# A change to a kernel

A Trainium2 kernel in Tile. Each change is traced through the code before it is run; then its result is given, and at the end why.

## The inputs

From the reference program:

~~~python
D_MODEL = 2048
BATCH = 1
SEQ = 256
DEPTH = 1
RET_H = 4
RET_DK = 256
RET_DV = 256
RET_W = RET_H * RET_DK
HG_H = 8
HG_DK = 128
HG_DV = 128
HG_W = HG_H * HG_DK
CHUNK = 128
IN_SIZES = [RET_W] * 4 + [HG_W] * 4 + [D_MODEL] * 2
IN_COLS = sum(IN_SIZES)
D_FF = 5632
CONV_W = 3
ROPE_BASE = 10000.0
NORM_EPS = 1e-6
HEAD_EPS = 1e-5
kernel_name = "hybrid_retention_hgrn2_convffn_adaln"
_drawn_inputs = setup_inputs
def setup_inputs(seed: int = 0) -> dict:
    key = jax.random.key(seed)
    ks = jax.random.split(key, 20)
    f32 = jnp.float32
    L = DEPTH
    nrm = lambda k, shape, scale: jax.random.normal(k, shape, f32) * scale
    x = nrm(ks[0], (BATCH, SEQ, D_MODEL), 1.0)
    c = nrm(ks[1], (BATCH, D_MODEL), 1.0)
    offset = jax.random.randint(ks[2], (BATCH, 1), 0, 1024, dtype=jnp.int32)
    positions = offset + jnp.arange(SEQ, dtype=jnp.int32)[None, :]
    return {
        "x": x,
        "c": c,
        "positions": positions,
        "w_ada": nrm(ks[3], (L, D_MODEL, 6 * D_MODEL), D_MODEL ** -0.5),
        "b_ada": nrm(ks[4], (L, 6 * D_MODEL), 0.01),
        "g_norm1": 1.0 + nrm(ks[5], (L, D_MODEL), 0.01),
        "w_in": nrm(ks[6], (L, D_MODEL, IN_COLS), D_MODEL ** -0.5),
        "w_ret_o": nrm(ks[7], (L, RET_H * RET_DV, D_MODEL), (RET_H * RET_DV) ** -0.5),
        "w_hg_o": nrm(ks[8], (L, HG_H * HG_DV, D_MODEL), (HG_H * HG_DV) ** -0.5),
        "w_out": nrm(ks[9], (L, D_MODEL, D_MODEL), D_MODEL ** -0.5),
        "hg_lb": nrm(ks[10], (L + 1, HG_W), 1.0),
        "g_norm2": 1.0 + nrm(ks[11], (L, D_MODEL), 0.01),
        "w_up": nrm(ks[12], (L, D_MODEL, 2 * D_FF), D_MODEL ** -0.5),
        "conv_w": nrm(ks[13], (L, CONV_W, 2 * D_FF), CONV_W ** -0.5),
        "conv_b": nrm(ks[14], (L, 2 * D_FF), 0.01),
        "w_down": nrm(ks[15], (L, D_FF, D_MODEL), D_FF ** -0.5),
        "g_final": 1.0 + nrm(ks[16], (D_MODEL,), 0.01),
    }
def setup_inputs(seed=0):
    import zlib
    import numpy as np
    out = dict(_drawn_inputs(seed))
    spreads = {}
    factors = {'b_ada': 3.334,
     'g_norm1': 8.0,
     'hg_lb': 3.11,
     'g_norm2': 8.0,
     'conv_b': 8.0,
     'g_final': 5.79}
    for name, (base, spread) in spreads.items():
        noise = np.random.default_rng([zlib.crc32(name.encode()), seed]).standard_normal(out[name].shape)
        drawn = base * np.exp(spread * noise) if base else spread * noise
        out[name] = __import__('jax').numpy.asarray(drawn.astype(out[name].dtype))
    for name, factor in factors.items():
        out[name] = (out[name] * factor).astype(out[name].dtype)
    return out
~~~

## The kernel

This version passes the check below. Parts that the changes do not touch are left out, as marked.

~~~python
import math
from collections import deque
from contextlib import ExitStack
import numpy as np
import concourse.bass as bass
import concourse.tile as tile
from concourse import mybir
from concourse._compat import with_exitstack
from concourse.masks import make_identity
F32 = mybir.dt.float32
F32R = mybir.dt.float32r
I32 = mybir.dt.int32
AF = mybir.ActivationFunctionType
ALU = mybir.AluOpType
P = 128
D = 2048
T = 256
NT = T // P
KT = D // P
RH, RD = 4, 256
HH, HD = 8, 128
W1 = 1024
FF = 5632
FT = FF // P
# ... lines 25 to 31 stand in the diff
ROWS = (C_HI, C_HI + G, C_RV, C_RV + G)
GW = 2 * G
LEVELS = (64, 32, 16, 8, 4, 2, 1)
TWO_PI = 2.0 * math.pi
def _two_pi_parts():
    a = np.float32(6.28125)
    b = np.float32(round((TWO_PI - float(a)) * 2**18) / 2**18)
    c = np.float32(TWO_PI - float(a) - float(b))
    return float(a), float(b), float(c)
class Kernel:
    def __init__(self, ctx, tc, a):
        self.tc, self.nc, self.a = tc, tc.nc, a
        self.consts = ctx.enter_context(tc.tile_pool(name="consts", bufs=1))
        self.wp = ctx.enter_context(tc.tile_pool(name="wp", bufs=1))
        self.sb = ctx.enter_context(tc.tile_pool(name="sb", bufs=1))
        self.ps = ctx.enter_context(tc.tile_pool(name="ps", bufs=1, space=bass.MemoryType.PSUM))
        self.back = [deque(), deque()]
        self.rate = [0.0, 0.0]
        self.credit = [0.0, 0.0]
        self.n = 0
    def blk(self, shape, dtype=F32, name="b"):
        self.n += 1
        return self.sb.tile(shape, dtype, name=f"{name}_{self.n}", tag="k4", bufs=27)
    def s2(self, shape, dtype=F32, name="m"):
        self.n += 1
# ... lines 57 to 72 stand in the diff
    def pace(self, q, us, steps):
        self.rate[q] = us / steps
        self.credit[q] = 0.0
    def turn(self, q):
        try:
            return next(self.back[q][0])
        except StopIteration:
            self.back[q].popleft()
            return 0.0
    def pump(self, part=1.0):
        for q in (1, 0):
            if not self.back[q]:
                self.credit[q] = 0.0
                continue
            self.credit[q] += self.rate[q] * part
            while self.back[q] and self.credit[q] > 0:
                self.credit[q] -= self.turn(q)
    def finish(self, *gens):
        for q in (1, 0):
            while any(g is b for b in self.back[q] for g in gens):
                self.turn(q)
    def load(self, src, m, w):
        self.n += 1
        raw = self.wp.tile([P, m, w], F32, name=f"raw_{self.n}", tag="raw", bufs=8)
        self.nc.sync.dma_start(out=raw, in_=src)
        return raw
    def split(self, raw, i, m):
        nc = self.nc
        w = raw.shape[2]
        self.n += 1
        wh = self.wp.tile([P, m, w], F32R, name=f"wh_{self.n}", tag="wh", bufs=4)
        wl = self.wp.tile([P, m, w], F32R, name=f"wl_{self.n}", tag="wl", bufs=4)
        nc.scalar.activation(wh, raw[:, i : i + m, :], AF.Copy)
        nc.vector.tensor_tensor(wl, raw[:, i : i + m, :], wh.bitcast(F32), ALU.subtract)
        return wh, wl
    def pieces(self, src, kts):
        for k in range(0, kts, 2):
            m = min(2, kts - k)
            raw = self.load(src[:, k : k + m, :], m, G)
            wh, wl = self.split(raw, 0, m)
            yield [(k + j, wh[:, j, :], wl[:, j, :]) for j in range(m)]
    def mm_rows(self, ps, act, wh, wl, first, last):
        nc = self.nc
# ... lines 116 to 148 stand in the diff
        make_identity(nc, self.ident)
        self.ones = c.tile([P, P], F32, name="ones")
        nc.vector.memset(self.ones, 1.0)
        self.eps1 = c.tile([P, 1], F32, name="eps1")
        nc.vector.memset(self.eps1, NORM_EPS)
        self.eps2 = c.tile([P, 1], F32, name="eps2")
        nc.vector.memset(self.eps2, HEAD_EPS)
        self.halfpi = c.tile([P, 1], F32, name="halfpi")
        nc.vector.memset(self.halfpi, math.pi / 2)
        self.sc = c.tile([P, D], F32, name="sc")
        for u in range(2):
            row = self.blk([1, GW], name="crow")
            nc.scalar.dma_start(out=row, in_=a["c"][:, u * GW : (u + 1) * GW])
            nc.scalar.activation(row, row, AF.Silu)
            nc.gpsimd.partition_broadcast(self.sc[:, u * GW : (u + 1) * GW], row)
    def small_loads(self):
        nc, a, c = self.nc, self.a, self.consts
        def ld(name, shape, dt=F32):
            t = c.tile(shape, dt, name=name)
            nc.gpsimd.dma_start(out=t, in_=a[name])
            return t
        self.badaT = ld("badaT", [P, 6, KT])
        self.gn1 = ld("gn1", [P, KT])
        self.gn2 = ld("gn2", [P, KT])
        self.gf = ld("gf", [P, KT])
# ... lines 174 to 177 left out
        self.convw = ld("convw", [P, 4, 2 * FT])
    def rstd(self, ss, n, eps, cols, name="rs"):
        nc = self.nc
        r = self.small([P, cols], name=name)
        nc.scalar.activation(r, ss, AF.Sqrt, bias=eps, scale=1.0 / n)
        nc.vector.reciprocal(r, r)
        return r
    def load_x(self):
        out = [self.blk([P, 4, T], name="xT") for _ in range(4)]
        for i in range(4):
            self.nc.sync.dma_start(out=out[i], in_=self.a["xT"][:, 4 * i : 4 * i + 4, :])
        return out
# ... lines 190 to 207 stand in the diff
        nc.vector.tensor_tensor(sq[0][:, :2, :], sq[0][:, :2, :], sq[0][:, 2:, :], ALU.add)
# ... lines 209 to 239 stand in the diff
    def trig(self):
        nc, c = self.nc, self.consts
        self.cos = c.tile([P, T], F32, name="cos")
        self.sin = c.tile([P, T], F32, name="sin")
        pos = self.s1([P, T], I32, name="pos")
        nc.gpsimd.dma_start(out=pos, in_=self.a["pos"].to_broadcast([P, T]))
        ang = self.s1([P, T], name="ang")
        n = self.s1([P, T], name="n")
        nc.vector.tensor_copy(ang, pos)
        nc.vector.tensor_scalar(ang, ang, self.freq, None, ALU.mult)
        magic = 12582912.0
        nc.vector.tensor_scalar(n, ang, 1.0 / TWO_PI, magic, ALU.mult, ALU.add)
        nc.vector.tensor_scalar(n, n, magic, None, ALU.subtract)
        yield 1.0
        for part in _two_pi_parts():
            nc.vector.scalar_tensor_tensor(ang, n, -part, ang, ALU.mult, ALU.add)
# ... lines 256 to 258 left out
        nc.scalar.activation(self.cos, n, AF.Sin, bias=self.halfpi, scale=-1.0)
        yield 1.3
    def lower_bound(self):
        nc, c = self.nc, self.consts
        self.lb = c.tile([P, HH], F32, name="lb")
        self.lb1 = c.tile([P, HH], F32, name="lb1")
        m = self.small([P, HH], name="lbm", bufs=1)
        e = self.small([P, 2, HH], name="lbe", bufs=1)
        nc.vector.tensor_tensor(m, self.lbT[:, 0, :], self.lbT[:, 1, :], ALU.max)
        for i in range(2):
            nc.vector.tensor_tensor(e[:, i, :], self.lbT[:, i, :], m, ALU.subtract)
        nc.scalar.activation(e, e, AF.Exp)
        nc.vector.tensor_tensor(m, e[:, 0, :], e[:, 1, :], ALU.add)
        nc.vector.reciprocal(m, m)
        nc.vector.tensor_tensor(self.lb, e[:, 0, :], m, ALU.mult)
        nc.vector.tensor_scalar(self.lb1, self.lb, -1.0, 1.0, ALU.mult, ALU.add)
        yield 1.0
    def to_T(self, src, b):
        ps = self.po()
        for j in range(2):
# ... lines 279 to 320 stand in the diff
        for h in range(4):
            nc.tensor.matmul(ps[:, h * P : (h + 1) * P], lhsT=ke[:, h, :], rhs=qe[:, h, :], start=True, stop=True)
        a01 = self.s2([P, 4, P], name="a01")
        nc.scalar.activation(a01, ps.rearrange("p (h t) -> p h t", h=4), AF.Copy)
        for c in range(2):
            ps = self.po()
            for h in range(4):
                nc.tensor.matmul(ps[:, h * P : (h + 1) * P], lhsT=k[:, h, c * P : (c + 1) * P], rhs=q[:, h, c * P : (c + 1) * P], start=True, stop=True)
            nc.vector.copy_predicated(at[:, :, c * P : (c + 1) * P], self.dmask[:, None, :].to_broadcast([P, 4, P]), ps.rearrange("p (h t) -> p h t", h=4))
            yield 0.7
        kt = self.blk([P, 4, T], name="kt")
        nc.gpsimd.memset(kt, 0.0)
        for lev, n in enumerate(LEVELS):
            def halves(z):
                return z.rearrange("p h (b n) -> p (h b) n", n=2 * n)
            bb, qq, kk, kd = halves(b), halves(q), halves(k), halves(kt)
            e = halves(self.blk([P, 4, T], name="e"))
# ... lines 338 to 346 stand in the diff
                nc.vector.tensor_tensor(kd[:, :, :n], e[:, :, :n], kk[:, :, :n], ALU.mult)
            yield 1.2
            ps = self.po()
            for h in range(4):
# ... lines 351 to 356 stand in the diff
            nc.vector.copy_predicated(dst, msk, ps.rearrange("p (h b n) -> p h b n", h=8, n=n))
            yield 0.7
        o = self.blk([P, NT, G], name="oh")
        for t in range(NT):
            ps = self.po()
            for h in range(4):
                cols = slice(h * P, (h + 1) * P)
                nc.tensor.matmul(ps[:, cols], lhsT=at[:, h, t * P : (t + 1) * P], rhs=v[:, t, cols], start=True, stop=t == 0)
                if t == 1:
                    nc.tensor.matmul(ps[:, cols], lhsT=a01[:, h, :], rhs=v[:, 0, cols], start=False, stop=True)
            ss = self.small([P, 4], name="ssh")
            sq = self.s2([P, P], name="sqh")
# ... lines 369 to 376 stand in the diff
        tmp = self.blk([P, 4, T], name="rtmp")
        cos, sin = (z[:, None, :].to_broadcast([P, 4, T]) for z in (self.cos, self.sin))
        nc.vector.tensor_tensor(tmp, src, sin, ALU.mult)
        yield 1.1
        nc.vector.tensor_tensor(src, src, cos, ALU.mult)
        yield 1.1
        s, t = (z.rearrange("p (h u) t -> p h u t", u=2) for z in (src, tmp))
# ... lines 384 to 390 stand in the diff
        qT, kT = rq, rk
        st = self.blk([P, 2, 3 * P], name="st")
        decay = self.blk([P, 2, 3 * P], name="decay")
        nc.gpsimd.dma_start(out=decay, in_=self.a["decay"][:, 2 * hb : 2 * hb + 2, :])
        for h in range(2):
            ps = self.po()
            for u in range(2):
                nc.tensor.matmul(ps[:, :T], lhsT=kT[:, 2 * h + u, :P], rhs=qT[:, 2 * h + u, :], start=u == 0, stop=u == 1)
            for u in range(2):
                nc.tensor.matmul(ps[:, T : 3 * P], lhsT=kT[:, 2 * h + u, P:], rhs=qT[:, 2 * h + u, P:], start=u == 0, stop=u == 1)
            nc.vector.tensor_tensor(st[:, h, :], ps[:, : 3 * P], decay[:, h, :], ALU.mult)
            yield 0.5
        o = self.blk([P, NT, G], name="or")
        for t in range(NT):
            ps = self.po()
            st6 = self.small([P, 2, 6], name="st6")
            mv = self.small([P, 2, 2], name="mv")
            for h in range(2):
                cols = slice(h * RD, (h + 1) * RD)
                if t == 0:
                    nc.tensor.matmul(ps[:, cols], lhsT=st[:, h, :P], rhs=v[:, 0, cols], start=True, stop=True)
                else:
                    nc.tensor.matmul(ps[:, cols], lhsT=st[:, h, P:T], rhs=v[:, 0, cols], start=True, stop=False)
                    nc.tensor.matmul(ps[:, cols], lhsT=st[:, h, T:], rhs=v[:, 1, cols], start=False, stop=True)
            for h in range(2):
                nc.vector.bn_stats(st6[:, h, :], ps[:, h * RD : (h + 1) * RD])
                nc.vector.bn_aggr(mv[:, h, :], st6[:, h, :])
            r = self.rstd(mv[:, :, 1], 1, self.eps2, 2, name="rsr")
            nb = self.small([P, 2], name="nb")
            nc.vector.scalar_tensor_tensor(nb, mv[:, :, 0], -1.0, r, ALU.mult, ALU.mult)
            for h in range(2):
                cols = slice(h * RD, (h + 1) * RD)
                nc.scalar.activation(o[:, t, cols], ps[:, cols], AF.Identity, bias=nb[:, h : h + 1], scale=r[:, h : h + 1])
# ... lines 424 to 438 stand in the diff
    def run(self):
        nc, a = self.nc, self.a
        c = self.consts
        self.gate = {}
        self.constants()
        self.norm_x()
        self.small_loads()
        s1 = c.tile([P, KT], F32, name="s1")
        t1 = c.tile([P, KT], F32, name="t1")
        self.sc2 = c.tile([P, KT], F32, name="sc2")
# ... lines 449 to 560 stand in the diff
        for i in range(FT // 2):
            if i % 2 == 0:
                gT.append(self.blk([P, 4, T], name="gT"))
            self.up_group(i, h2T, gT)
        h2T = None
        self.down(gT, x1, g2)
    def squares(self, x, sqs, add):
        for u in range(2):
            sq = self.s2([P, 2, T], name="sq")
            self.nc.scalar.activation(sq, x[:, 2 * u : 2 * u + 2, :], AF.Square)
            if add and sqs:
                self.nc.vector.tensor_tensor(sqs[0], sqs[0], sq, ALU.add)
            else:
                sqs.append(sq)
# ... lines 575 to 585 stand in the diff
            for kt, wh, wl in step:
                act = h2T[kt // 2][:, kt % 2, :]
                for j in range(4):
                    cs = slice(j * P, (j + 1) * P)
                    nc.tensor.matmul(ps[j], lhsT=wh[:, cs], rhs=act, start=kt == 0, stop=False)
                    nc.tensor.matmul(ps[j][:, :T], lhsT=wl[:, cs], rhs=act[:, :T], start=False, stop=kt == KT - 1)
            self.pump(len(step) / 2)
        us = []
        for j in range(4):
            ct = 2 * i + j if j < 2 else FT + 2 * i + j - 2
            y = self.s1([P, T], name="uy")
            u = self.s1([P, T], name="u")
            nc.scalar.activation(y, ps[j][:, T:], AF.Copy)
            nc.vector.tensor_tensor(y, y, ps[j][:, :T], ALU.add)
            w = [self.convw[:, n, ct : ct + 1] for n in range(4)]
            nc.scalar.activation(u, y, AF.Identity, bias=w[3], scale=w[2])
            nc.vector.scalar_tensor_tensor(u[:, 1:], y[:, : T - 1], w[1], u[:, 1:], ALU.mult, ALU.add)
            nc.vector.scalar_tensor_tensor(u[:, 2:], y[:, : T - 2], w[0], u[:, 2:], ALU.mult, ALU.add)
            if j < 2:
                nc.scalar.activation(u, u, AF.Silu)
            us.append(u)
        for j in range(2):
            kt = 2 * i + j
            nc.vector.tensor_tensor(gT[kt // 4][:, kt % 4, :], us[j], us[2 + j], ALU.mult)
    def down(self, gT, x1, g2):
# ... lines 611 to 635 stand in the diff
            if k % 4 == 3:
                nc.sync.dma_start(out=a["out"][:, k - 3 : k + 1, :], in_=x1[k // 4])
@with_exitstack
def layer_kernel(ctx: ExitStack, tc: tile.TileContext, aps):
    Kernel(ctx, tc, aps).run()
def _pack(w):
    k, n = w.shape
    return np.ascontiguousarray(w.reshape(k // P, P, n).transpose(1, 0, 2))
def _groups(w, starts):
    return np.stack([_pack(w[:, s : s + G]) for s in starts])
def _tables():
    t = np.arange(P)
    lmask = np.zeros((P, len(LEVELS), 64), np.int32)
    for i, n in enumerate(LEVELS):
        cols = t.reshape(-1, 2, n)[:, 1, :].reshape(-1)
        lmask[:, i, :] = (t[:, None] // (2 * n) == cols[None, :] // (2 * n)) & (t[:, None] % (2 * n) < n)
    dmask = np.eye(P, dtype=np.int32)
    gamma = np.float32(1.0) - np.exp2(np.float32(-5.0) - np.arange(RH, dtype=np.float32))
# ... lines 654 to 658 left out
    freq = np.float32(10000.0) ** (-np.arange(0, RD, 2, dtype=np.float32) / np.float32(RD))
    return {
        "lmask": lmask,
        "dmask": dmask,
        "decay": np.ascontiguousarray(decay, dtype=np.float32),
        "freq": np.ascontiguousarray(freq.astype(np.float32).reshape(P, 1)),
    }
def _arrays(x, c, positions, w_ada, b_ada, g_norm1, w_in, w_ret_o, w_hg_o, w_out, hg_lb, g_norm2, w_up, conv_w, conv_b, w_down, g_final):
    cols = lambda v: np.ascontiguousarray(v.reshape(-1, P).T)
    wada, win, wup = w_ada[0], w_in[0], w_up[0]
    out = {
        "xT": _pack(np.ascontiguousarray(x[0].T)),
        "c": c.reshape(1, D),
        "pos": positions.reshape(1, T),
        "badaT": np.ascontiguousarray(b_ada[0].reshape(6, KT, P).transpose(2, 0, 1)),
        "gn1": cols(g_norm1[0]),
        "gn2": cols(g_norm2[0]),
        "lbT": np.ascontiguousarray(hg_lb.reshape(2, HH, P).transpose(2, 0, 1)),
        "convw": np.ascontiguousarray(np.concatenate([conv_w[0], conv_b], axis=0).reshape(4, 2 * FT, P).transpose(2, 0, 1)),
        "gf": cols(g_final),
        "wb": _groups(win, [C_HG, C_HG + G, C_RG, C_RG + G]),
        "wab": _groups(win, [z + j * G for z in (C_GB, C_GA) for j in range(4)]),
        "whg": _groups(w_hg_o[0], [j * G for j in range(4)]),
        "wret": _groups(w_ret_o[0], [j * G for j in range(4)]),
        "wout": _groups(w_out[0], [j * G for j in range(4)]),
# ... lines 684 to 694 stand in the diff
    out["gate1"] = adaT[2]
    out["gate2"] = adaT[5]
    out.update(_tables())
    return out
def build(shapes):
    import concourse.bacc as bacc
    nc = bacc.Bacc("TRN2", target_bir_lowering=False, num_devices=1)
    aps = {}
    for name, (shape, dtype) in shapes.items():
        aps[name] = nc.dram_tensor(f"in_{name}", shape, mybir.dt.from_np(np.dtype(dtype)), kind="ExternalInput").ap()
    aps["out"] = nc.dram_tensor("out_0", (P, KT, T), F32, kind="ExternalOutput").ap()
# ... lines 706 to 708 left out
def kernel(**inputs):
    from concourse.bass_utils import run_bass_kernel_spmd
    arrays = _arrays(**{k: np.asarray(v) for k, v in inputs.items()})
    nc = build({k: (v.shape, v.dtype) for k, v in arrays.items()})
    r = run_bass_kernel_spmd(nc, [{f"in_{k}": v for k, v in arrays.items()}], core_ids=[0])
    return np.ascontiguousarray(np.asarray(r.results[0]["out_0"]).transpose(2, 1, 0)).reshape(1, T, D)
~~~

## The check

Each version is built for the chip and then run in the instruction-level simulator with its race detector on. The run must end, and the outputs must be finite and agree with the reference within bounds. A version can fail by a data race, a semaphore race, a deadlock, NaN or inf, wrong values, a read of memory that it has not written, or a refusal by the build. The simulator fills memory that was never written with NaN and refuses most reads of bytes that still belong to an earlier tile. Tile gives a tile its slot at its first write; tiles of one tag take their slots in the order in which the code first writes them, while other ready work may be reordered; a deadlock over slots is found when the kernel is built.

## Change 1, to the kernel above

~~~diff
--- before.py
+++ after.py
@@ -25,7 +25,10 @@
 G = 512
 NORM_EPS = 1e-6
 HEAD_EPS = 1e-5
-CHUNKS = (2, 2, 3, 4, 5)
+FIRST = 4
+RESIDENT = 2
+ADA_EVERY = 10.5
+LAG = 2
 C_RQ, C_RK, C_RV, C_RG, C_HQ, C_HF, C_HI, C_HG = (i * W1 for i in range(8))
 C_GA, C_GB = 8 * W1, 8 * W1 + D
 ATT = (C_HF, C_HF + G, C_HQ, C_HQ + G, C_HI, C_HI + G, C_RQ, C_RQ + G, C_RK, C_RK + G, C_RV, C_RV + G)
@@ -57,16 +60,25 @@
         return self.sb.tile(shape, dtype, name=f"{name}_{self.n}", tag="k2", bufs=5)
     def s1(self, shape, dtype=F32, name="h"):
         self.n += 1
-        return self.sb.tile(shape, dtype, name=f"{name}_{self.n}", tag="k1", bufs=8)
+        return self.sb.tile(shape, dtype, name=f"{name}_{self.n}", tag="k1", bufs=7)
     def small(self, shape, dtype=F32, name="s", bufs=4):
         self.n += 1
         return self.sb.tile(shape, dtype, name=f"{name}_{self.n}", tag=name, bufs=bufs)
     def pg(self):
         self.n += 1
-        return self.ps.tile([P, 2, G], F32, name=f"pg_{self.n}", tag="pg", bufs=2)
+        t = self.ps.tile([P, 2, G], F32, name=f"pg_{self.n}", tag="pg", bufs=2)
+        return [t[:, 0, :], t[:, 1, :], t]
     def po(self):
         self.n += 1
         return self.ps.tile([P, G], F32, name=f"po_{self.n}", tag="po", bufs=4)
+    def po2(self):
+        return [self.po(), self.po(), None]
+    def parts(self, ps, rows):
+        w = 1 if rows else 2
+        if ps[2] is not None:
+            z = ps[2]
+            return [(slice(0, 2 * w), z if rows else z.rearrange("p u (j t) -> p (u j) t", j=2))]
+        return [(slice(u * w, (u + 1) * w), ps[u].rearrange("p (j t) -> p j t", j=w)) for u in range(2)]
     def start(self, gen, q=0):
         self.back[q].append(gen)
         return gen
@@ -116,33 +128,39 @@
         for t in range(NT):
             hi = act[:, t * P : (t + 1) * P]
             lo = act[:, T + t * P : T + (t + 1) * P]
-            nc.tensor.matmul(ps[:, t, :], lhsT=hi, rhs=wh, start=first, stop=False)
-            nc.tensor.matmul(ps[:, t, :], lhsT=hi, rhs=wl, start=False, stop=False)
-            nc.tensor.matmul(ps[:, t, :], lhsT=lo, rhs=wh, start=False, stop=last)
+            nc.tensor.matmul(ps[t], lhsT=hi, rhs=wh, start=first, stop=False)
+            nc.tensor.matmul(ps[t], lhsT=hi, rhs=wl, start=False, stop=False)
+            nc.tensor.matmul(ps[t], lhsT=lo, rhs=wh, start=False, stop=last)
     def mm_cols(self, ps, act, wh, wl, first, last, tiles=range(4)):
         nc = self.nc
         hi, lo = act[:, :T], act[:, T:]
         for j in tiles:
             cs = slice(j * P, (j + 1) * P)
-            out = ps[:, j // 2, j % 2 * T : (j % 2 + 1) * T]
+            out = ps[j // 2][:, j % 2 * T : (j % 2 + 1) * T]
             nc.tensor.matmul(out, lhsT=wh[:, cs], rhs=hi, start=first and j % 2 == 0, stop=False, skip_group_check=True)
             nc.tensor.matmul(out, lhsT=wh[:, cs], rhs=lo, start=False, stop=False, skip_group_check=True)
             nc.tensor.matmul(out, lhsT=wl[:, cs], rhs=hi, start=False, stop=last, skip_group_check=True)
-    def group(self, mm, src, hT, kt0, kts):
-        ps = self.pg()
-        for step in self.pieces(src, kts):
+    def products(self, mm, ps, src, act, k0, kts, hold=0, first=True, last=True):
+        held = []
+        for step in self.pieces(src[:, k0 : k0 + kts, :], kts):
             for kt, wh, wl in step:
-                mm(ps, hT[(kt0 + kt) // 2][:, (kt0 + kt) % 2, :], wh, wl, kt == 0, kt == kts - 1)
+                if kt >= kts - hold:
+                    held.append((kt, wh, wl))
+                else:
+                    mm(ps, act(k0 + kt), wh, wl, first and kt == 0, last and kt == kts - 1)
             self.pump(len(step) / 2)
+        for j in range(4 if held else 0):
+            for kt, wh, wl in held:
+                self.mm_cols(ps, act(k0 + kt), wh, wl, kt == 0, kt == kts - 1, [j])
         return ps
-    def rows(self, *args):
-        return self.group(self.mm_rows, *args)
-    def cols(self, *args):
-        return self.group(self.mm_cols, *args).rearrange("p u (j t) -> p (u j) t", j=2)
+    def rows(self, src, act, k0=0, kts=KT, ps=None):
+        return self.parts(self.products(self.mm_rows, ps or self.pg(), src, act, k0, kts), True)
+    def cols(self, src, act, k0=0, kts=KT, ps=None, hold=0):
+        return self.parts(self.products(self.mm_cols, ps or self.pg(), src, act, k0, kts, hold), False)
     def put_split(self, dst, src):
         nc = self.nc
-        nc.scalar.activation(dst[:, :T], src, AF.Copy)
-        nc.vector.tensor_tensor(dst[:, T:], src, dst[:, :T].bitcast(F32), ALU.subtract)
+        nc.scalar.activation(dst[:, :, :T], src, AF.Copy)
+        nc.vector.tensor_tensor(dst[:, :, T:], src, dst[:, :, :T].bitcast(F32), ALU.subtract)
     def constants(self):
         nc, a, c = self.nc, self.a, self.consts
         self.ident = c.tile([P, P], F32, name="ident")
@@ -190,18 +208,16 @@
     def total(self, ps, parts):
         for i, z in enumerate(parts):
             self.nc.tensor.matmul(ps, lhsT=self.ones, rhs=z, start=i == 0, stop=i == len(parts) - 1)
-    def token_rstd(self, ps):
-        r = self.s1(list(ps.shape), name="tr")
+    def token_rstd(self, ps, r):
         self.nc.scalar.activation(r, ps, AF.Sqrt, bias=self.eps1, scale=1.0 / D)
         self.nc.vector.reciprocal(r, r)
-        return r
     def norm_x(self):
         nc = self.nc
-        self.xrT = self.load_x()
+        self.xT = self.load_x()
         sq = []
         for i in range(4):
             z = self.blk([P, 4, T], name="sq")
-            nc.scalar.activation(z, self.xrT[i], AF.Square)
+            nc.scalar.activation(z, self.xT[i], AF.Square)
             sq.append(z)
         for i in range(1, 4):
             nc.vector.tensor_tensor(sq[0], sq[0], sq[i], ALU.add)
@@ -209,31 +225,37 @@
         nc.vector.tensor_tensor(sq[0][:, 0, :], sq[0][:, 0, :], sq[0][:, 1, :], ALU.add)
         ps = self.po()[:, :T]
         self.total(ps, [sq[0][:, 0, :]])
-        r = self.token_rstd(ps)
-        for i in range(4):
-            nc.vector.tensor_tensor(self.xrT[i], self.xrT[i], r[:, None, :].to_broadcast([P, 4, T]), ALU.mult)
-    def ada_dot(self, src, dst):
+        self.rx = self.consts.tile([P, T], F32, name="rx")
+        self.token_rstd(ps, self.rx)
+    def modulated(self, dst, x, k, sc, sh, r):
+        nc = self.nc
+        kk = slice(k, k + 1)
+        h = self.s1([P, T], name="h")
+        nc.vector.scalar_tensor_tensor(h, x[k // 4][:, k % 4, :], sc[:, kk], r, ALU.mult, ALU.mult)
+        nc.scalar.activation(dst[:, :T], h, AF.Identity, bias=sh[:, kk])
+        nc.vector.scalar_tensor_tensor(dst[:, T:], h, sh[:, kk], dst[:, :T].bitcast(F32), ALU.add, ALU.subtract)
+    def ada_dot(self, src, bias, dst):
         nc = self.nc
         part = self.small([P, 2], name="dot")
         for u in range(2):
             raw = self.load(src[:, u * GW : (u + 1) * GW], 1, GW)
             nc.vector.scalar_tensor_tensor(raw[:, 0, :], raw[:, 0, :], 1.0, self.sc[:, u * GW : (u + 1) * GW], ALU.mult, ALU.mult, accum_out=part[:, u : u + 1])
-        nc.vector.tensor_tensor(dst, part[:, 0:1], part[:, 1:2], ALU.add)
+        nc.vector.scalar_tensor_tensor(dst, part[:, 0:1], bias, part[:, 1:2], ALU.add, ALU.add)
     def scale_shift(self, name, k, sc, sh, blk_sc, blk_sh, gn):
         nc = self.nc
         kk = slice(k, k + 1)
         for u, (z, b) in enumerate(((sc, blk_sc), (sh, blk_sh))):
-            self.ada_dot(self.a[name][k, u], z[:, kk])
-            nc.vector.tensor_tensor(z[:, kk], z[:, kk], self.badaT[:, b, kk], ALU.add)
-            yield 2.4
-        nc.vector.scalar_tensor_tensor(sc[:, kk], sc[:, kk], 1.0, gn[:, kk], ALU.add, ALU.mult)
+            self.ada_dot(self.a[name][k, u], self.badaT[:, b, kk], z[:, kk])
+            if u == 0:
+                nc.vector.scalar_tensor_tensor(sc[:, kk], sc[:, kk], 1.0, gn[:, kk], ALU.add, ALU.mult)
+            yield 2.35
     def gate_cols(self, name, block):
         gate = self.consts.tile([P, KT], F32, name=name)
         self.gate[name] = gate
         for k in range(KT):
-            self.ada_dot(self.a[name][k], gate[:, k : k + 1])
+            kk = slice(k, k + 1)
+            self.ada_dot(self.a[name][k], self.badaT[:, block, kk], gate[:, kk])
             yield 2.35
-        self.nc.vector.tensor_tensor(gate, gate, self.badaT[:, block, :], ALU.add)
     def ada2(self):
         for k in range(KT):
             yield from self.scale_shift("ada2", k, self.sc2, self.sh2, 4, 3, self.gn2)
@@ -279,42 +301,36 @@
             for t in range(NT):
                 self.nc.tensor.transpose(ps[:, (2 * j + t) * P : (2 * j + t + 1) * P], src[:, t, (b + j) * P : (b + j + 1) * P], self.ident)
         return ps.rearrange("p (j t) -> p j t", j=2)
-    def hgrn(self, hb, hf, hq, v):
+    def hgrn(self, hb, hf, hq, v, gates):
         nc = self.nc
         f = self.blk([P, 4, T], name="f")
+        k = self.blk([P, 4, T], name="k")
+        b = self.blk([P, 4, T], name="b")
         nc.scalar.activation(f, hf, AF.Sigmoid)
         for h in range(4):
-            g = 4 * hb + h
-            nc.vector.tensor_scalar(f[:, h, :], f[:, h, :], self.lb1[:, g : g + 1], self.lb[:, g : g + 1], ALU.mult, ALU.add)
-        yield 0.8
-        l0 = self.blk([P, 4, T], name="l0")
-        l1 = self.blk([P, 4, T], name="l1")
-        nc.vector.tensor_scalar(l0, f, 2.0**-62, None, ALU.max)
-        nc.vector.tensor_scalar(l1, f, 2.0**62, 1.0, ALU.mult, ALU.min)
-        nc.vector.tensor_scalar(l1, l1, 2.0**-64, None, ALU.max)
-        yield 1.8
-        nc.scalar.activation(l0, l0, AF.Ln)
-        nc.scalar.activation(l1, l1, AF.Ln)
-        k = f
-        nc.vector.tensor_scalar(k, f, -1.0, 1.0, ALU.mult, ALU.add)
-        nc.vector.tensor_tensor(l0, l0, l1, ALU.add)
-        yield 1.7
-        b = l1
+            g = slice(4 * hb + h, 4 * hb + h + 1)
+            nc.scalar.activation(f[:, h, :], f[:, h, :], AF.Identity, bias=self.lb[:, g], scale=self.lb1[:, g])
+        nc.scalar.activation(k, f, AF.Identity, bias=self.ones[:, 0:1], scale=-1.0)
+        nc.vector.tensor_scalar(f, f, 2.0**-116, None, ALU.max)
+        nc.scalar.activation(f, f, AF.Sqrt)
+        nc.scalar.activation(f, f, AF.Ln)
+        yield 0.6
         for h in range(4):
             for c in range(2):
                 x = slice(c * P, (c + 1) * P)
-                nc.vector.tensor_tensor_scan(b[:, h, x], self.ones, l0[:, h, x], 0.0, ALU.mult, ALU.add)
+                nc.vector.tensor_tensor_scan(b[:, h, x], self.ones, f[:, h, x], 0.0, ALU.mult, ALU.add)
             yield 0.7
+        f = None
         q = self.blk([P, 4, T], name="q")
         nc.scalar.activation(q, hq, AF.Silu)
         at = self.blk([P, 4, T], name="at")
         nc.gpsimd.memset(at, 0.0)
         ke = self.s2([P, 4, P], name="ke")
         qe = self.s2([P, 4, P], name="qe")
-        nc.scalar.activation(qe, b[:, :, P:], AF.Exp)
+        nc.scalar.activation(qe, b[:, :, P:], AF.Exp, scale=2.0)
         nc.vector.tensor_tensor(qe, qe, q[:, :, P:], ALU.mult)
         nc.vector.tensor_tensor(ke, b[:, :, P - 1 : P].to_broadcast([P, 4, P]), b[:, :, :P], ALU.subtract)
-        nc.scalar.activation(ke, ke, AF.Exp)
+        nc.scalar.activation(ke, ke, AF.Exp, scale=2.0)
         nc.vector.tensor_tensor(ke, ke, k[:, :, :P], ALU.mult)
         yield 1.8
         ps = self.po()
@@ -338,9 +354,9 @@
             nc.vector.tensor_tensor(e, bb, bb[:, :, n - 1 : n].to_broadcast([P, 2 * T // n, 2 * n]), ALU.subtract)
             eq = self.s2([P, 2 * T], name="eq")
             eqv = eq.rearrange("p (b n) -> p b n", n=n)
-            nc.scalar.activation(eqv, e[:, :, n:], AF.Exp)
+            nc.scalar.activation(eqv, e[:, :, n:], AF.Exp, scale=2.0)
             if n > 1:
-                nc.scalar.activation(e[:, :, :n], e[:, :, :n], AF.Exp, scale=-1.0)
+                nc.scalar.activation(e[:, :, :n], e[:, :, :n], AF.Exp, scale=-2.0)
             yield 1.1
             nc.vector.tensor_tensor(eqv, eqv, qq[:, :, n:], ALU.mult)
             if n > 1:
@@ -351,6 +367,12 @@
                 for c in range(2):
                     j = 2 * h + c
                     nc.tensor.matmul(ps[:, j * 64 : (j + 1) * 64], lhsT=(kt if n > 1 else k)[:, h, c * P : (c + 1) * P], rhs=eq[:, j * 64 : (j + 1) * 64], start=True, stop=True)
+            if n >= 32:
+                for z in range(0, P, 2 * n):
+                    dst = at[z : z + n].rearrange("p h (c t) -> p (h c) t", c=2)[:, :, z + n : z + 2 * n]
+                    nc.scalar.activation(dst, ps[z : z + n].rearrange("p (j t) -> p j t", j=8)[:, :, z // 2 : z // 2 + n], AF.Copy)
+                yield 0.1
+                continue
             nb = 64 // n
             dst = at.rearrange("p h (c b u n) -> p (h c) b u n", c=2, u=2, n=n)[:, :, :, 1, :]
             msk = self.lmask[:, lev, :].rearrange("p (b n) -> p b n", n=n)[:, None, :, :].to_broadcast([P, 8, nb, n])
@@ -369,8 +391,10 @@
             for h in range(4):
                 nc.scalar.activation(sq, ps[:, h * P : (h + 1) * P], AF.Square, accum_out=ss[:, h : h + 1])
             r = self.rstd(ss, HD, self.eps2, 4, name="rsh")
-            nc.vector.tensor_tensor(o[:, t, :].rearrange("p (h d) -> p h d", h=4), ps.rearrange("p (h d) -> p h d", h=4), r[:, :, None].to_broadcast([P, 4, P]), ALU.mult)
-            yield 0.8
+            for h in range(4):
+                cols = slice(h * P, (h + 1) * P)
+                nc.vector.scalar_tensor_tensor(o[:, t, cols], ps[:, cols], r[:, h : h + 1], gates[hb][:, t, cols], ALU.mult, ALU.mult)
+            yield 1.1
         self.oh[hb] = o
     def rope(self, src):
         nc = self.nc
@@ -384,7 +408,7 @@
         nc.vector.tensor_tensor(s[:, :, 0, :], s[:, :, 0, :], t[:, :, 1, :], ALU.subtract)
         nc.vector.tensor_tensor(s[:, :, 1, :], s[:, :, 1, :], t[:, :, 0, :], ALU.add)
         yield 1.2
-    def retention(self, hb, rq, rk, v):
+    def retention(self, hb, rq, rk, v, gates):
         nc = self.nc
         yield from self.rope(rq)
         yield from self.rope(rk)
@@ -424,15 +448,13 @@
             yield 1.2
         self.orr[hb] = o
     def gated(self, o, gate):
-        nc = self.nc
-        nc.vector.tensor_tensor(o, o, gate, ALU.mult)
-        yield 1.1
+        if gate is not None:
+            self.nc.vector.tensor_tensor(o, o, gate, ALU.mult)
+            yield 1.1
         out = []
         for b in range(0, 4, 2):
             og = self.blk([P, 2, 2 * T], F32R, name="og")
-            ps = self.to_T(o, b)
-            for j in range(2):
-                self.put_split(og[:, j, :], ps[:, j, :])
+            self.put_split(og, self.to_T(o, b))
             out.append(og)
             yield 0.8
         return out
@@ -449,112 +471,126 @@
         self.sh2 = c.tile([P, KT], F32, name="sh2")
         self.oh, self.orr = [None, None], [None, None]
         hT = [None] * 8
-        def make_h(k0, m):
-            for k in range(k0, k0 + m):
-                if hT[k // 2] is None:
-                    hT[k // 2] = self.blk([P, 2, 2 * T], F32R, name="hT")
-                h = self.s1([P, T], name="h")
-                nc.scalar.activation(h, self.xrT[k // 4][:, k % 4, :], AF.Identity, bias=t1[:, k : k + 1], scale=s1[:, k : k + 1])
-                self.put_split(hT[k // 2][:, k % 2, :], h)
-        def ada1(ks):
-            for k in ks:
-                yield from self.scale_shift("ada1", k, s1, t1, 1, 0, self.gn1)
-                make_h(k, 1)
-                yield 0.4
-        for _ in ada1(range(CHUNKS[0])):
-            pass
+        def act(k):
+            return hT[k // 2][:, k % 2, :]
+        def ada1(k):
+            yield from self.scale_shift("ada1", k, s1, t1, 1, 0, self.gn1)
+            if k % 2 == 0:
+                hT[k // 2] = self.blk([P, 2, 2 * T], F32R, name="hT")
+            self.modulated(act(k), self.xT, k, s1, t1, self.rx)
+            yield 0.7
+        accs = [self.blk([P, NT, G] if c0 in ROWS else [P, 4, T], name="p") for c0 in ATT]
+        done = [0] * len(ATT)
+        mms = [self.mm_rows if c0 in ROWS else self.mm_cols for c0 in ATT]
+        def take(g, ps, fresh):
+            for at, z in self.parts(ps, ATT[g] in ROWS):
+                dst = accs[g][:, at, :]
+                if fresh:
+                    nc.scalar.activation(dst, z, AF.Copy)
+                else:
+                    nc.vector.tensor_tensor(dst, dst, z, ALU.add)
+        ada = [ada1(k) for k in range(KT)]
+        ps = [self.po2(), self.po2(), self.pg(), self.pg()][:FIRST]
+        for k in range(2):
+            for _ in ada[k]:
+                pass
+            for g in range(FIRST):
+                (step,) = self.pieces(a["wa"][g][:, k : k + 1, :], 1)
+                mms[g](ps[g], act(k), step[0][1], step[0][2], k == 0, k == 1 and g >= RESIDENT)
+        for gen in ada[2:]:
+            self.start(gen, 1)
         self.start(self.trig())
         self.start(self.lower_bound())
-        k0 = 0
-        accs, att = [], []
-        last = len(CHUNKS) - 1
-        for ci, m in enumerate(CHUNKS):
-            steps = (m + 1) // 2
-            if ci < last:
-                nxt = self.start(ada1(range(k0 + m, k0 + m + CHUNKS[ci + 1])), 1)
-                self.pace(1, 5.3 * CHUNKS[ci + 1], len(ATT) * steps - 2)
-                self.pace(0, 3.5, 2 * len(ATT) * steps)
+        for g in range(FIRST):
+            done[g] = 2
+            if g >= RESIDENT:
+                take(g, ps[g], True)
+        self.pace(1, 5.6, ADA_EVERY / 2)
+        self.pace(0, 3.5, 24)
+        work = 2 * FIRST
+        g = FIRST
+        att, gates = [], []
+        while min(done) < KT:
+            have = min(KT, 2 + int((work - LAG) / ADA_EVERY))
+            m = have - done[g]
+            if m > 0:
+                self.finish(*ada[:have])
+                if g < RESIDENT:
+                    self.products(mms[g], ps[g], a["wa"][g], act, done[g], m, first=False, last=have == KT)
+                    if have == KT:
+                        take(g, ps[g], True)
+                else:
+                    take(g, self.products(mms[g], self.pg(), a["wa"][g], act, done[g], m), done[g] == 0)
+                done[g] = have
+                work += m
+                for hb in range(2):
+                    for kind, first in ((self.hgrn, 0), (self.retention, 6)):
+                        gs = [first + hb, first + 2 + hb, first + 4 + hb]
+                        if g in gs and min(done[i] for i in gs) == KT:
+                            self.pace(0, 14.0, 24)
+                            att.append(self.start(kind(hb, *(accs[i] for i in gs), gates)))
             else:
-                self.pace(0, 14.0, 6 * steps)
-            for gi, col0 in enumerate(ATT):
-                rows = col0 in ROWS
-                ps = (self.rows if rows else self.cols)(a[f"wa{ci}"][gi], hT, k0, m)
-                if ci == 0:
-                    accs.append(self.blk([P, NT, G] if rows else [P, 4, T], name="p"))
-                    nc.scalar.activation(accs[gi], ps, AF.Copy)
-                else:
-                    nc.vector.tensor_tensor(accs[gi], accs[gi], ps, ALU.add)
-                if ci == last and gi in (4, 5):
-                    hb = gi - 4
-                    att.append(self.start(self.hgrn(hb, accs[hb], accs[2 + hb], accs[4 + hb])))
-                if ci == last and gi in (10, 11):
-                    hb = gi - 10
-                    att.append(self.start(self.retention(hb, accs[6 + hb], accs[8 + hb], accs[10 + hb])))
-            if ci < last:
-                self.finish(nxt)
-            k0 += m
-        self.xrT = None
+                work += 0.5
+            g = (g + 1) % len(ATT)
+            if have == KT and done[0] < KT:
+                g = min(i for i in range(len(ATT)) if done[i] < KT)
+        self.xT = None
         del accs
         g1 = self.start(self.gate_cols("gate1", 2), 1)
         ada2 = self.start(self.ada2(), 1)
         self.pace(0, 92.0 + 11.0, 84)
-        self.pace(1, 46.0, 96)
-        gates, sgb, sga = [], [], []
+        self.pace(1, 68.0, 96)
+        sgb, sga = [], []
         for j in range(4):
-            ps = self.rows(a["wb"][j], hT, 0, KT)
             gates.append(self.blk([P, NT, G], name="gt"))
-            nc.scalar.activation(gates[j], ps, AF.Silu)
+            for at, z in self.rows(a["wb"][j], act):
+                nc.scalar.activation(gates[j][:, at, :], z, AF.Silu)
         og = [[], []]
         def gating(i):
             for hb in range(2):
-                og[i] += yield from self.gated((self.oh, self.orr)[i][hb], gates[2 * i + hb])
+                og[i] += yield from self.gated((self.oh, self.orr)[i][hb], gates[2 + hb] if i else None)
         att.append(self.start(gating(0)))
         att.append(self.start(gating(1)))
         for j in range(8):
-            ps = self.cols(a["wab"][j], hT, 0, KT)
             gt = self.blk([P, 4, T], name="gt")
-            nc.scalar.activation(gt, ps, AF.Sigmoid)
+            for at, z in self.cols(a["wab"][j], act):
+                nc.scalar.activation(gt[:, at, :], z, AF.Sigmoid)
             (sgb if j < 4 else sga).append(gt)
         hT = None
         self.finish(*att)
-        self.pace(1, 66.0, 60)
+        self.pace(1, 44.0, 60)
         for j in range(4):
-            ps = self.cols(a["whg"][j], og[0], 0, 8)
-            nc.vector.tensor_tensor(sgb[j], sgb[j], ps, ALU.mult)
+            for at, z in self.cols(a["whg"][j], lambda k: og[0][k // 2][:, k % 2, :], 0, 8):
+                nc.vector.tensor_tensor(sgb[j][:, at, :], sgb[j][:, at, :], z, ALU.mult)
         og[0] = None
         mT = []
         for j in range(4):
-            ps = self.cols(a["wret"][j], og[1], 0, 8)
-            nc.vector.tensor_tensor(sga[j], sga[j], ps, ALU.mult)
+            for at, z in self.cols(a["wret"][j], lambda k: og[1][k // 2][:, k % 2, :], 0, 8):
+                nc.vector.tensor_tensor(sga[j][:, at, :], sga[j][:, at, :], z, ALU.mult)
             nc.vector.tensor_tensor(sga[j], sga[j], sgb[j], ALU.add)
             for u in range(2):
                 m = self.blk([P, 2, 2 * T], F32R, name="mT")
-                for i in range(2):
-                    self.put_split(m[:, i, :], sga[j][:, 2 * u + i, :])
+                self.put_split(m, sga[j][:, 2 * u : 2 * u + 2, :])
                 mT.append(m)
         og = sga = sgb = None
         self.finish(g1)
         x1 = self.load_x()
         sqs = []
         for j in range(4):
-            ps = self.cols(a["wout"][j], mT, 0, KT)
+            ps = self.cols(a["wout"][j], lambda k: mT[k // 2][:, k % 2, :], hold=8 * (j == 3))
             self.residual(x1[j], ps, "gate1", j)
             self.squares(x1[j], sqs, j < 3)
         mT = None
         self.finish(ada2)
         ps = self.po()[:, :T]
         self.total(ps, [z[:, i, :] for z in sqs for i in range(2)])
-        r = self.token_rstd(ps)
+        r = self.s1([P, T], name="tr")
+        self.token_rstd(ps, r)
         h2T = []
         for k in range(KT):
             if k % 2 == 0:
                 h2T.append(self.blk([P, 2, 2 * T], F32R, name="h2T"))
-            dst = h2T[k // 2][:, k % 2, :]
-            kk = slice(k, k + 1)
-            h = self.s1([P, T], name="h")
-            nc.vector.scalar_tensor_tensor(h, x1[k // 4][:, k % 4, :], self.sc2[:, kk], r, ALU.mult, ALU.mult)
-            nc.scalar.activation(dst[:, :T], h, AF.Identity, bias=self.sh2[:, kk])
-            nc.vector.scalar_tensor_tensor(dst[:, T:], h, self.sh2[:, kk], dst[:, :T].bitcast(F32), ALU.add, ALU.subtract)
+            self.modulated(h2T[k // 2][:, k % 2, :], x1, k, self.sc2, self.sh2, r)
         g2 = self.start(self.gate_cols("gate2", 5), 1)
         self.pace(1, 38.0, 160)
         gT = []
@@ -575,11 +611,13 @@
     def residual(self, x, ps, gate, j):
         for i in range(4):
             g = self.gate[gate][:, 4 * j + i : 4 * j + i + 1]
-            self.nc.vector.scalar_tensor_tensor(x[:, i, :], ps[:, i, :], g, x[:, i, :], ALU.mult, ALU.add)
+            for at, z in ps:
+                if at.start <= i < at.stop:
+                    self.nc.vector.scalar_tensor_tensor(x[:, i, :], z[:, i - at.start, :], g, x[:, i, :], ALU.mult, ALU.add)
     def up_group(self, i, h2T, gT):
         nc = self.nc
         if i % 2:
-            ps = [z[:, u, :] for z in (self.pg(), self.pg()) for u in range(2)]
+            ps = self.pg()[:2] + self.pg()[:2]
         else:
             ps = [self.po() for _ in range(4)]
         for step in self.pieces(self.a["wup"][i], KT):
@@ -611,25 +649,23 @@
         nc, a = self.nc, self.a
         gs = []
         sqs = []
+        def act(kt):
+            if kt == 2 * len(gs):
+                z = self.blk([P, 2, 2 * T], F32R, name="gs")
+                self.put_split(z, gT[kt // 4][:, kt % 4 : kt % 4 + 2, :])
+                gs.append(z)
+            return gs[kt // 2][:, kt % 2, :]
+        self.finish(g2)
         for j in range(4):
-            ps = self.pg()
-            for step in self.pieces(a["wdown"][j], FT):
-                for kt, wh, wl in step:
-                    if j == 0:
-                        if kt % 2 == 0:
-                            gs.append(self.blk([P, 2, 2 * T], F32R, name="gs"))
-                        self.put_split(gs[kt // 2][:, kt % 2, :], gT[kt // 4][:, kt % 4, :])
-                    self.mm_cols(ps, gs[kt // 2][:, kt % 2, :], wh, wl, kt == 0, kt == FT - 1)
-                self.pump(len(step) / 2)
-            ps = ps.rearrange("p u (j t) -> p (u j) t", j=2)
+            ps = self.cols(a["wdown"][j], act, 0, FT, self.pg() if j % 2 else self.po2(), hold=8 * (j == 3))
             if j == 0:
                 gT = None
-                self.finish(g2)
             self.residual(x1[j], ps, "gate2", j)
             self.squares(x1[j], sqs, j < 3)
         ps = self.po()[:, :T]
         self.total(ps, [z[:, i, :] for z in sqs for i in range(2)])
-        r = self.token_rstd(ps)
+        r = self.s1([P, T], name="tr")
+        self.token_rstd(ps, r)
         for k in range(KT):
             z = x1[k // 4][:, k % 4, :]
             nc.vector.scalar_tensor_tensor(z, z, self.gf[:, k : k + 1], r, ALU.mult, ALU.mult)
@@ -684,11 +720,7 @@
         "wdown": _groups(w_down[0], [j * G for j in range(4)]),
         "wup": np.stack([_pack(np.concatenate([wup[:, 2 * i * P : 2 * (i + 1) * P], wup[:, FF + 2 * i * P : FF + 2 * (i + 1) * P]], axis=1)) for i in range(FT // 2)]),
     }
-    k0 = 0
-    for ci, m in enumerate(CHUNKS):
-        rows = slice(k0 * P, (k0 + m) * P)
-        out[f"wa{ci}"] = _groups(win[rows], ATT)
-        k0 += m
+    out["wa"] = _groups(win, ATT)
     adaT = np.ascontiguousarray(wada.T).reshape(6, KT, P, D)
     out["ada1"] = np.ascontiguousarray(adaT[[1, 0]].transpose(1, 0, 2, 3))
     out["ada2"] = np.ascontiguousarray(adaT[[4, 3]].transpose(1, 0, 2, 3))
~~~

### Trace

1. Hunks in order.
- Constants: `CHUNKS` becomes `FIRST = 4`, `RESIDENT = 2`, `ADA_EVERY = 10.5`, `LAG = 2`.
- Tag "k1" goes from 8 to 7 slots. `pg()` returns two bank views plus the tile, `po2()` returns two "po" banks, and `parts` maps either form to accumulator slices.
- `mm_rows`/`mm_cols` index `ps[t]` and `ps[j // 2]`. `products` gains `hold`, and `put_split` becomes 3-D.
- `norm_x` keeps x and stores `self.rx`. `modulated` and the bias in `ada_dot` are new.
- `hgrn` uses Sqrt and Ln with scale 2, direct copies for n >= 32, and reads `gates[hb]` at its output stage.
- `run` has a new schedule over the 12 groups `ATT`. `gates` starts empty, and each tile is appended before its `rows` call.
- `residual`, `up_group` and `down` adopt the new PSUM form. Host side: one array `wa`.

2. PSUM. "pg" is 2 slots of 2 banks and "po" is 4 slots of 1 bank, so 8 banks. Groups 0 and 1 hold all four "po" slots until their `take`. Can a background generator ask for "po" earlier? The `trig` and `lower_bound` lines shown take none. `hgrn` and `retention` start only when three groups reach 16, and step 5 shows that this comes after groups 0 and 1 are taken. The `norm_x` bank is freed by its Sqrt. No cycle here.

3. Accumulation. In `mm_cols`, `start=first and j % 2 == 0` clears the bank once at j=0 or j=2, and the odd j finds its bits clear and overwrites, as the Trainium skill's PSUM page states for groups on disjoint columns. Resident groups continue with `first=False`, so no later clear falls on them. The held form at j=3 runs kt 8..15 (or 36..43) with `kt == 0` false. It keeps 4 pieces, matching 4 "wh" and 4 "wl" slots. This closes.

4. Space and shapes. `rx` adds 1 KiB per partition and the lost "k1" slot returns 1 KiB. During the schedule "k4" holds at most 12 accumulators, 4 xT and 8 hT, 24 of 27; with the xT tiles already past their last read, the f, k, b of `hgrn` make at most 23. `up_group` needs four live u plus a y or two of 7 "k1" slots. For n=32 the direct copies use partitions 0:32 and 64:96 and columns `z // 2`, 0 and 32, of each 64-wide block; n=64 uses 0:64. The rows and columns select the proper blocks.

5. Schedule by hand, `have = 2 + int((work-2)/10.5)`, starting at work 8, g=4. Entries are g: have (m).
- 4:2(2), 5:2(2), 6:2(2), 7:3(3), 8:3(3), 9:3(3), 10:4(4), 11:4(4), giving work 31.
- 0:4(2), 1:4(2), 2:5(3), 3:5(3), 4:5(3), 5:6(4), 6:6(4), 7:6(3), 8:7(4), 9:7(4), 10:7(3), 11:8(4), giving work 70.
- 0:8(4), 1:8(4), 2:9(4), 3:9(4), 4:10(5), 5:10(4), 6:10(4), 7:11(5), 8:11(4), 9:12(5), 10:12(5), 11:13(5), giving work 123.
- 0:13(5), 1:14(6), 2:14(5), 3:15(6), 4:15(5), then g=5 at work 150: 148/10.5 gives 14, so have=16 (6).

Now `have == KT and done[0] < KT` sends g to 0. The last m are 0:3, 1:2, 2:2, 3:1, 4:1, 5:0, 6:6, 7:5, 8:5, 9:4, 10:4, 11:3. After g=3, groups 1, 3 and 5 are all at 16, so `hgrn(1)` starts first; `hgrn(0)` follows after g=4. The retentions start after g=10 and g=11.

6. Question: can `hgrn` reach `gates[hb]` before that tile is written? Yields before the output stage: 0.6; 4 × 0.7 = 2.8; 1.8; 2 × 0.7 = 1.4; seven levels of 1.1 + 1.2 = 16.1; 2 × 0.1 + 5 × 0.7 = 3.7. The sum is 0.6 + 2.8 + 1.8 + 1.4 + 16.1 + 3.7 = 26.4. Before this, q 0 only held `trig` and `lower_bound`. About 78 pump units at 3.5/24 give about 11 of credit, against visible yields of a few units, so both are exhausted.

7. Progress of `hgrn(1)`, the front of q 0, at rate 14/24 = 0.583 per unit.
- g=4: pump(0.5), credit 0.29, one turn, position 0.6. Starting `hgrn(0)` resets the credit.
- g=6, 3 pumps: positions 1.3, 2.0, 2.7, credit -0.35.
- g=7, 2.5 units: 3.4, then 5.2, credit -1.39.
- g=8, 2.5 units: 5.9, credit -0.63.
- g=9, 2 units: 6.6, credit -0.17.
- g=10, 2 units: 7.7, then the credit is reset.
- g=11, 1.5 units: 8.9, then reset.

The position entering the gate phase is 8.9.

8. Gate phase. `self.pace(0, 92.0 + 11.0, 84)` gives 1.226 per pump, credit 0. Each `rows(a["wb"][j], act)` has 8 steps and so 8 pumps, all inside `products`. The output stage runs once 8.9 + 1.226N > 26.4, that is N > 14.3, so at N=15. Pumps 1 to 8 belong to j=0 and 9 to 16 to j=1. N=15 is therefore the seventh pump of j=1.

At that moment `gates.append(self.blk([P, NT, G], name="gt"))` has run for j=1, so `gates[1]` exists and no IndexError stops the build. Its only writer, `nc.scalar.activation(gates[j][:, at, :], z, AF.Silu)`, comes in the body of the `for` over `self.rows(...)`, after all 8 pumps. The resumed generator issues `scalar_tensor_tensor(o[:, t, cols], ps[:, cols], r[:, h : h + 1], gates[hb][:, t, cols], ...)` with hb=1, t=0. This is a read in program order before any write of the tile. Tile derives dependencies from accesses in that order, so no edge makes the read wait for the later Silu. The tile has no slot yet either, since the slot comes at the first write.

9. How sensitive is this? By N=16 the position is 8.9 + 19.6 = 28.5, a margin of 2.1 over 26.4. Had `hgrn(0)` been first, it would have needed gates[0], written after N=8, and been safe; the early completion of group 5 puts hb=1 in front. `self.finish(*att)` comes much later and does not hold the generator back.

10. Other places. In `down`, `act` builds `gs` in order during j=0, and `finish(g2)` precedes the residuals. `residual` covers i 0..3 through `at`. `gating(0)` stands behind the hgrn generators in q 0, and `gates[2 + hb]` is read behind both retentions, far later. The factor 2 after Sqrt and Ln restores the logarithm, and the floor 2^-116 becomes 2^-58, finite.

11. Ranking. One fault was found, fixed by the trace of the Python code and hence independent of timing: `hgrn(1)` reads `gates[1]` before its only write. Forecast: it fails as a read of a tile never written, whether the build or the simulator meets it first.

Verdict before the run: it reads memory that it has not written, or goes out of bounds (chance of passing: 7 in 100).

### Result

The version read memory that it had not written, or went out of bounds.

~~~text
RuntimeError: Attempt to read data for sbuf tensor gt_471_3502 (id: 564) accessed memory that's potentially conflicting with
  - b_384_2819 (line 57, id: 467)
~~~

## Trying a fix

Step 8 already found it. Recounting the name counter gives `hgrn(1)` the `b` tile 384 and `gates[1]` the number 471, so `gt_471` is read before its Silu, over `b_384`. The repair must publish a gate only once written and make `hgrn` wait for it.

~~~diff
--- before.py
+++ after.py
@@ -379,4 +379,6 @@
             nc.vector.copy_predicated(dst, msk, ps.rearrange("p (h b n) -> p h b n", h=8, n=n))
             yield 0.7
+        while len(gates) <= hb:
+            yield 0.5
         o = self.blk([P, NT, G], name="oh")
         for t in range(NT):
@@ -543,7 +545,8 @@
         sgb, sga = [], []
         for j in range(4):
-            gates.append(self.blk([P, NT, G], name="gt"))
+            gt = self.blk([P, NT, G], name="gt")
             for at, z in self.rows(a["wb"][j], act):
-                nc.scalar.activation(gates[j][:, at, :], z, AF.Silu)
+                nc.scalar.activation(gt[:, at, :], z, AF.Silu)
+            gates.append(gt)
         og = [[], []]
         def gating(i):
~~~

The length of `gates` now counts written tiles, so every gate read follows its Silu. The wait spends credit, so `pump` ends, and `finish(*att)` comes after all four gates. `hgrn(1)` waits at pumps 15 and 16 holding only `at` and `v`, with no PSUM slot. The later work slips by about a pump; the k4 count by hand stays near 26 of 27. The remaining risk is a value or race fault in the unrun tail. Chance of passing: 84 in 100.

The patched version passed the check.

The pass confirms that no gate is read before it is written and that the slots suffice; the patched version was not run on a chip. The patch cures the fault. The forecast's "holding only `at` and `v`" leaves out `a01`, and "about a pump" is false: five yields of 0.5 spend 2.5 units, two pumps at 1.226. `hgrn(0)`, next in q 0, is put off by as much.

## Why change 1 failed

Tile draws its dependencies from accesses in program order, so a read issued before the tile's only write has nothing to wait for. Before the change only `gated` read the gates, and `gating` was started after the loop that wrote all four; the change moved the read into `hgrn`. A chip would be harmed too: the output would be multiplied by old bytes, likely the scan sums.

The trace in hindsight. The forecast was right, and by the true cause. Step 8 decided it, on the counts of steps 6 and 7; these hold on a recount, as do the schedule of step 5 (work 31, 70, 123, 150) and the start of `hgrn(1)` ahead of `hgrn(0)`. Step 6 assumed that `trig` and `lower_bound` were exhausted, with a few lines of `trig` left out; the tile number 471, which fits the whole count, supports that. The failing run said little about accumulation and the square-root logarithm; the patched version keeps those lines and passed.

To carry over. When a background generator newly reads a tile through a shared list, check that the tile enters the list only after its write is issued and that the generator waits for it there; where nothing enforces this, count the generator's yields against the pumps to show that its read cannot come before that write.
